# A change to a kernel

A Trainium2 kernel in raw Bass. Each change is traced through the code before it is run; then its result is given, and at the end why.

## The inputs

From the reference program:

~~~python
D_MODEL = 1024
BATCH = 1
SEQ = 512
DEPTH = 2
N_EVEN = (DEPTH + 1) // 2
N_ODD = DEPTH // 2
MLA_HEADS = 8
MLA_Q_RANK = 384
MLA_KV_RANK = 256
MLA_NOPE = 64
MLA_ROPE = 32
MLA_V = 64
MLA_QK = MLA_NOPE + MLA_ROPE
Q_BLOCK = 128
RET_HEADS = 8
RET_DK = 64
RET_DV = 64
RET_CHUNK = 128
RET_DECAY_BASE = 5.0
GLA_HEADS = 4
GLA_DK = 128
GLA_DV = 256
GLA_GATE_RANK = 16
GLA_TAU = 16.0
GLA_CHUNK = 64
D_FF = 2816
CONV_W = 3
ROPE_THETA = 10000.0
EPS = 1e-6
EVEN_SPLIT = (MLA_Q_RANK, MLA_KV_RANK, MLA_ROPE,
              RET_HEADS * RET_DK, RET_HEADS * RET_DK, RET_HEADS * RET_DV, RET_HEADS * RET_DV)
EVEN_IN = MLA_Q_RANK + MLA_KV_RANK + MLA_ROPE + 2 * RET_HEADS * RET_DK + 2 * RET_HEADS * RET_DV
EVEN_OUT = MLA_HEADS * MLA_V + RET_HEADS * RET_DV
ODD_SPLIT = (GLA_HEADS * GLA_DK, GLA_HEADS * GLA_DK, GLA_HEADS * GLA_DV, GLA_HEADS * GLA_DV,
             GLA_GATE_RANK, GLA_GATE_RANK)
ODD_OUT = GLA_HEADS * GLA_DV
D_MIX = D_MODEL
FOX_HEADS = 8
N_GROUPS = 4
def setup_inputs(seed=0):
    out = dict(first_inputs(seed))
    for name, value in second_inputs(seed + 1).items():
        if name != "x":
            out[name + "_2"] = value
    return out
def setup_inputs(seed=0):
    import zlib
    import numpy as np
    out = dict(_drawn_inputs(seed))
    spreads = {}
    factors = {'mla_q_norm': 8.0,
     'mla_kv_norm': 8.0,
     'mla_q_head_norm': 8.0,
     'mla_k_head_norm': 8.0,
     'ret_out_norm': 13.175,
     'gla_b_gate_fwd': 2.996,
     'gla_b_gate_bwd': 3.142,
     'gla_out_norm': 12.255,
     'ffn_conv_b': 2.75,
     's5_a_re_2': 64.0,
     's5_a_im_2': 31.928,
     's5_log_dt_2': 36.304,
     's5_b_re_2': 45.888,
     's5_b_im_2': 49.872,
     's5_c_re_2': 48.296,
     's5_c_im_2': 51.496,
     's5_b_glu_2': 200.0,
     'mlstm_conv_b_2': 48.455,
     'mlstm_i_bias_2': 64.0,
     'moe_b_group_2': 27.109,
     'moe_b_expert_2': 27.149,
     'ffn_norm': 4.205}
    for name, (base, spread) in spreads.items():
        noise = np.random.default_rng([zlib.crc32(name.encode()), seed]).standard_normal(out[name].shape)
        drawn = base * np.exp(spread * noise) if base else spread * noise
        out[name] = jnp.asarray(drawn.astype(out[name].dtype))
    for name, factor in factors.items():
        out[name] = (out[name] * factor).astype(out[name].dtype)
    return out
~~~

## The kernel

This version passes the check below. Parts that the changes do not touch are left out, as marked.

~~~python
from contextlib import ExitStack
import numpy as np
import concourse.bass as bass
from concourse import mybir
ALU = mybir.AluOpType
ACT = mybir.ActivationFunctionType
F32 = mybir.dt.float32
F16 = mybir.dt.float16
U32 = mybir.dt.uint32
I32 = mybir.dt.int32
AX = mybir.AxisListType.X
MUL, ADD, SUB, MAX, MIN = ALU.mult, ALU.add, ALU.subtract, ALU.max, ALU.min
S = 512
D = 1024
KT = 8
# ... lines 16 to 69 left out
    def up(self, *event):
        self.n += 1
        self.at[event] = self.n
        return self.sem, 1
# ... lines 74 to 79 left out
    def past(self, *event):
        return self.sem, self.at[event]
# ... lines 82 to 84 left out
    def past(self, *event):
        return self.sem, 0
# ... lines 87 to 94 left out
    def wait_ge(self, sem, value):
        if self.seen.get(id(sem), 0) < value:
            self.seen[id(sem)] = value
            self.e.wait_ge(sem, value)
class Parts:
    def __init__(self, hi, lo, inv, sig, tag, inv_at, hi_sig=None):
        self.hi, self.lo, self.inv, self.sig, self.tag, self.inv_at = hi, lo, inv, sig, tag, inv_at
# ... lines 102 to 106 left out
class Kernel:
# ... lines 108 to 121 left out
        self.PB = [ctx.enter_context(nc.psum_tensor(f"PB{i}", [128, S], F32)) for i in range(8)]
# ... lines 123 to 125 left out
        self.wide8 = self.wide.rearrange("p (t s) -> p t s", t=8)
# ... lines 127 to 144 left out
    def t(self, i, p0=0, p1=128):
        return self.T[p0:p1, i, :]
# ... lines 147 to 149 left out
    def cst(self, name, p=128, a=0, n=None):
        c, w = CST[name]
        n = w if n is None else n
        return self.csts[0:p, c + a:c + a + n]
# ... lines 154 to 160 left out
        lo = [self.WS[:, j, 1, n * q:n * q + n] for q in range(4)]
# ... lines 162 to 210 left out
def dve_scale(k, e, w, i):
    if i >= len(CHUNKS):
        return
    _, ar, tot, s, inv, tmp = k.split_cols(i)
# ... lines 215 to 231 left out
    _, raw, hi, lo = k.quarters(i)
# ... lines 233 to 251 left out
def dve_tile_scale(k, e, w, name, t, act):
    i, _ = place(name, t)
    _, _, _, _, inv, _ = k.split_cols(i)
# ... lines 255 to 371 left out
        e.scalar_tensor_tensor(lo[i], src, k.sc[:, 40:41], hi[i], MUL, SUB).then_inc(*v.up("lo", tag, i))
# ... lines 373 to 410 left out
def dve_added(k, e, w, stage, then, t):
    v, a = k.s(f"dve_{stage}"), k.s(f"act_{stage}")
    i = t - 1
    if then in ("rms", "mean") and 1 <= i < ADDED:
# ... lines 415 to 421 left out
        first = k.x[0] if then == "mean" and i == 1 else src[0]
# ... lines 423 to 483 left out
def even0_tiles(k):
    class At:
# ... lines 486 to 506 left out
        rows = [k.flat(22 + 2 * j, 24 + 2 * j, 768) for j in range(4)]
        kT, v, qT = [k.t(i) for i in range(8)], [k.t(8 + i) for i in range(4)], [k.t(34 + i) for i in range(8)]
        prob = [[k.wide8[:, 3 * u + i, :] for i in range(3)] for u in range(2)]
        probT = [[k.t(17), k.t(18)], [k.t(20), k.t(21)]]
# ... lines 511 to 521 left out
def even0_pe(k, e, w):
    m, p, a, v, g = even0_tiles(k), k.s("pe_even0"), k.s("act_even0"), k.s("dve_even0"), k.s("pool_even0")
    PB = k.PB
# ... lines 525 to 567 left out
    def value(s):
        j, i = s % 4, s // 4
        for u in range(2):
            w.wait_ge(*v.past("weigh", 2 * i + u, j))
        if s == 0:
            w.wait_ge(*a.past("rstd", "cq"))
        if i >= 2 and j == 0:
            w.wait_ge(*a.past("ret_out", i - 2))
        for u in range(2):
            h = 2 * i + u
            e.matmul(PB[4 + i % 2][64 * u:64 * u + 64, :], m.rv[j][:, 64 * h:64 * h + 64], m.st[2 * (s % 2) + u], start=j == 0,
                     stop=j == 3, skip_group_check=True).then_inc(*p.up("ret_value", h, j))
# ... lines 580 to 714 left out
def even0_act(k, e, w):
    m, p, a, v, g = even0_tiles(k), k.s("pe_even0"), k.s("act_even0"), k.s("dve_even0"), k.s("pool_even0")
    PB, H = k.PB, k.h
# ... lines 718 to 830 left out
    def prob(n, u):
# ... lines 832 to 908 left out
def even0_dve(k, e, w):
    m, p, a, v, g = even0_tiles(k), k.s("pe_even0"), k.s("act_even0"), k.s("dve_even0"), k.s("pool_even0")
    PB, H = k.PB, k.h
# ... lines 912 to 917 left out
        e.scalar_tensor_tensor(k.as_lo[i], m.h0[i], k.sc[:, 64:65], k.as_hi[i], MUL, SUB).then_inc(*v.up("lo", "norm", i))
# ... lines 919 to 1089 left out
    def share(n, u):
        w.wait_ge(*a.past("prob", n, u))
        e.reciprocal(m.den[u][n % 2], m.den[u][n % 2]).then_inc(*v.up("inv", n, u))
        w.wait_ge(*v.now())
        e.tensor_scalar(m.prob[u][n % 3], m.prob[u][n % 3], m.den[u][n % 2], None, MUL).then_inc(*v.up("share", n, u))
# ... lines 1095 to 1098 left out
        e.tensor_copy(m.probT[1][n % 2], PB[1][:, :]).then_inc(*v.up("turn", n))
# ... lines 1100 to 1145 left out
def ffn_at(k, layer):
    class At:
        stage, before = f"ffn{layer}", ("even0", "odd0")[layer]
        up, down = f"w_up{layer}", f"w_down{layer}"
# ... lines 1150 to 1153 left out
        s, inv = (k.sc[:, 40:41], k.sc[:, 88:89]), (k.sc[:, 41:42], k.sc[:, 89:90])
        hi = [k.t(i).bitcast(F16)[:, 0:S] for i in range(FF)]
        lo = [k.t(i).bitcast(F16)[:, S:2 * S] for i in range(FF)]
# ... lines 1157 to 1168 left out
def s5_pe(k, e, w, t):
# ... lines 1170 to 1182 left out
    if t == S5_KERN:
        w.wait_ge(*v.past("s5_out", 3))
        w.wait_ge(*a.past("s5_turn", 0))
        for c in range(4):
            for z in range(2):
                for q in range(4):
                    st = 32 * (4 * c + q)
                    out = k.PB[4][32 * q:32 * q + 32, 128 * c:128 * c + 128].rearrange("p (j o) -> p j o", j=4)
                    x = e.matmul(out, z5.bb[z][:, st:st + 32], z5.out4[z][:, :, st:st + 32], start=z == 0, stop=z == 1,
                                 skip_group_check=True)
# ... lines 1193 to 1397 left out
def ffn_act(k, e, w, layer):
# ... lines 1399 to 1409 left out
    def hi(i):
        g = int(i >= EARLY)
        w.wait_ge(*v.past("inv", "hid", g))
# ... lines 1413 to 1439 left out
def ffn_dve(k, e, w, layer):
# ... lines 1441 to 1449 left out
    def total(g):
        a0, a1 = ((0, EARLY), (EARLY, FF))[g]
        w.wait_ge(*k.s("act_junk").past(m.stage, "hid", a1 - 1))
        if g:
            w.wait_ge(*v.past("inv", "hid", 0))
# ... lines 1455 to 1460 left out
        e.scalar_tensor_tensor(m.lo[i], m.hid[i], m.s[int(i >= EARLY)], m.hi[i], MUL, SUB).then_inc(*v.up("lo", "hid", i))
# ... lines 1462 to 1501 left out
def dve_down(k, e, w, m):
    v = k.s(f"dve_{m.stage}")
    for t in range(8):
        dve_ahead(k, e, w, m.down, t, m.parts)
        i, out = place(m.down, t)[0], k.x[t]
        _, _, _, _, inv, _ = k.split_cols(i)
        late = k.sc[:, 36 + i % 4:37 + i % 4]
        w.wait_ge(*v.past("inv", "hid", 1))
        e.tensor_tensor(late, inv, m.inv[1], MUL).then_inc(*v.up("late", t))
# ... lines 1511 to 1538 left out
        hi, lo = [x.bitcast(F16)[:, 0:S] for x in gr], [x.bitcast(F16)[:, S:2 * S] for x in gr]
# ... lines 1540 to 1546 left out
def gla_state_past(h, n):
    back = 1 if h < 2 else 2
# ... lines 1549 to 1551 left out
    return k.PB[b[0 if q in (1, 2) else 1]][:, 256 * (q // 2):256 * (q // 2) + 256]
# ... lines 1553 to 1571 left out
def odd0_pe(k, e, w):
    m, p, a, v, g = odd0_at(k), k.s("pe_odd0"), k.s("act_odd0"), k.s("dve_odd0"), k.s("pool_odd0")
    PB = k.PB
# ... lines 1575 to 1635 left out
    def state(h, n):
        for d in range(2):
# ... lines 1638 to 1640 left out
            elif (h, n) == (2, 1):
                w.wait_ge(*v.past("inv", "mix"))
# ... lines 1643 to 1645 left out
        for d in range(2):
            c = n if d == 0 else 7 - n
            r0, q = 64 * (c % 2), c // 2
            e.matmul(PB[gla_state(h, n, d)][:, 0:256], m.kc[h][d][r0:r0 + 64, 128 * q:128 * q + 128],
                     m.gv[r0:r0 + 64, q, 256 * h:256 * h + 256], start=True, stop=True, skip_group_check=True).then_inc(
                *p.up("state", h, n, d))
    def inter(h, n):
# ... lines 1653 to 1655 left out
        for d in range(2):
            c = n if d == 0 else 7 - n
            r0, q = 64 * (c % 2), c // 2
            e.matmul(gla_out(k, h, q)[r0:r0 + 64, :], m.qb[h][d][:, 64 * c:64 * c + 64], m.sst[d][(n + 1) % 2], start=False,
                     stop=False, skip_group_check=True).then_inc(*p.up("inter", h, n, d))
    def back(h):
        w.wait_ge(*a.past("on", h, 3))
        for i in range(2):
            for q in range(4):
                o = 256 * q + 128 * i
                x = e.transpose(gla_back(k, h, i)[:, 128 * q:128 * q + 128], m.on[:, o:o + 128], k.cst("ident"))
            x.then_inc(*p.up("back", h, i))
    for h in range(4):
        intra(h)
        for n in range(8):
# ... lines 1671 to 1677 left out
            if (h, n) == (1, 6):
# ... lines 1679 to 1681 left out
                e.matmul(PB[0][:, 0:1], k.cst("ones"), k.small[:, 288:289], start=True, stop=True).then_inc(*p.up("bound"))
# ... lines 1683 to 1711 left out
def odd0_act(k, e, w):
    m, p, a, v, g = odd0_at(k), k.s("pe_odd0"), k.s("act_odd0"), k.s("dve_odd0"), k.s("pool_odd0")
    PB, H = k.PB, k.h
# ... lines 1715 to 1717 left out
    def gate(h, s, d):
# ... lines 1719 to 1747 left out
        if s == 7:
            w.wait_ge(*p.past("T", h, d))
            e.activation(m.kc[h][d], PB[tb][:, :], ACT.Copy).then_inc(*a.up("kdn", h, d))
# ... lines 1751 to 1776 left out
    def normed_rows(h):
# ... lines 1778 to 1782 left out
        if h:
            w.wait_ge(*p.past("back", h - 1, 1))
        for q in range(4):
            e.activation(m.on[:, 256 * q:256 * q + 256], gla_out(k, h, q), ACT.Copy, scale=m.ss[h % 2][:, q:q + 1]).then_inc(
# ... lines 1787 to 1791 left out
    def head_hi(h):
        w.wait_ge(*v.past("inv", "mix"))
# ... lines 1794 to 1813 left out
def odd0_dve(k, e, w):
    m, p, a, v, g = odd0_at(k), k.s("pe_odd0"), k.s("act_odd0"), k.s("dve_odd0"), k.s("pool_odd0")
    PB, H = k.PB, k.h
# ... lines 1817 to 1863 left out
    def head_out(h, i):
        w.wait_ge(*p.past("back", h, i))
# ... lines 1866 to 1873 left out
        e.scalar_tensor_tensor(m.lo[i], H[i], k.sc[:, 40:41], m.hi[i], MUL, SUB).then_inc(*v.up("lo", "mix", i))
    for h in range(4):
        for n in range(8):
# ... lines 1877 to 1899 left out
            if (h, n) == (1, 7):
# ... lines 1901 to 1903 left out
                scale_of(e, w, v, k.small[:, 289:290], 19, k.sc[:, 40:41], k.sc[:, 41:42], k.small[:, 290:291], "inv", "mix")
# ... lines 1905 to 1957 left out
def pe_layernorm(k, e, w, layer):
# ... lines 1959 to 1965 left out
    for i in range(KT):
        w.wait_ge(*a.past("ln_square", i))
        e.matmul(k.PB[1][:, :], k.cst("ones"), k.t(36 + i % 2), start=i == 0, stop=i == KT - 1).then_inc(*p.up("ln_sum", i))
    for n in range(2):
        for j in range(4):
            x = e.matmul(k.PB[7][32 * j:32 * j + 32, :], m.gwr[:, 4 * n + j, :], k.x[4 * n + j], start=n == 0, stop=n == 1,
                         skip_group_check=True)
# ... lines 1973 to 1977 left out
def act_layernorm(k, e, w, layer):
# ... lines 1979 to 1981 left out
    e.activation(k.t(39), k.PB[3][:, :], ACT.Copy, scale=1.0 / D).then_inc(*a.up("ln_mean"))
# ... lines 1983 to 1989 left out
def dve_layernorm(k, e, w, layer):
# ... lines 1991 to 1993 left out
    e.tensor_reduce(m.fold, k.cst("ident").rearrange("p (j e) -> p e j", j=4), AX, ADD).then_inc(*v.up("fold"))
# ... lines 1995 to 2005 left out
def pool_layernorm(k, e, w, layer, *done):
    m, stage = moe_at(k, layer), MIXER[layer]
    a, v, p, g = (k.s(f"{n}_{stage}") for n in ("act", "dve", "pe", "pool"))
    for event in done:
        w.wait_ge(*event)
    row = 2 * layer
    e.dma_start(k.T[:, 47, 0:160], k.ins[f"w_route{layer}"]).then_inc(*k.s("in_route").dma(layer))
    e.iota(m.slot.bitcast(I32), [[1, S]], base=0, channel_multiplier=0).then_inc(*g.up("slot_int"))
    w.wait_ge(*g.now())
    e.tensor_copy(m.slot, m.slot.bitcast(I32)).then_inc(*g.up("slot"))
    e.iota(m.num.bitcast(I32), [[1, NE]], base=0, channel_multiplier=0).then_inc(*g.up("num_int"))
    e.iota(m.tok.bitcast(I32), [[128, 4]], base=0, channel_multiplier=1).then_inc(*g.up("tok_int"))
    e.memset(m.fresh, 1.0).then_inc(*g.up("fresh", 0))
    e.memset(m.fresh64, 1.0).then_inc(*g.up("fresh", 1))
    e.memset(m.one16, 1.0).then_inc(*g.up("one16"))
    e.memset(m.gwr, 0.0).then_inc(*g.up("gain_route_zero"))
    e.memset(m.xT[0][0:64, :], 0.0).then_inc(*g.up("zero"))
    w.wait_ge(*g.now())
    e.tensor_copy(m.num, m.num.bitcast(I32)).then_inc(*g.up("num_copy"))
    e.tensor_copy(m.tok, m.tok.bitcast(I32)).then_inc(*g.up("tok"))
    e.memset(by4(m.fresh)[:, :, 0:1], 0.0).then_inc(*g.up("fresh", 2))
    e.memset(by4(m.fresh64)[:, :, 0:1], 0.0).then_inc(*g.up("fresh", 3))
    w.wait_ge(*g.now())
    e.tensor_scalar(m.tok16, m.tok, -2048.0, None, ADD).then_inc(*g.up("tok16"))
    e.tensor_scalar(m.own, m.num, 64.0, -1.0, MUL, ADD).then_inc(*g.up("own"))
    e.dma_start(k.out_d[layer][64 * NU - 64:64 * NU, :], m.xT[0][0:64, :]).then_inc(*k.s("out_zero").dma(layer))
    w.wait_ge(*k.s("in_route").past(layer))
    e.tensor_tensor(m.gwr[:, :, 0:20], m.wr, k.col("lng", 8 * row, n=8).unsqueeze(2).to_broadcast([128, 8, 20]), MUL).then_inc(
        *g.up("gain_route"))
    w.wait_ge(*a.past("ln_rstd"))
    w.wait_ge(*p.past("parts"))
    for i in range(4, KT):
        e.tensor_tensor(k.x[i], k.x[i], k.t(38), MUL).then_inc(*g.up("ln_scale", i))
def even1_at(k):
    class At:
        fq, fk = [k.t(i) for i in range(4)], [k.t(4 + i) for i in range(4)]
        vv = [k.t(8 + i) for i in range(4)]
        u = [k.t(i) for i in range(16, 20)]
        cum, c, t2, one = (k.t(i, 0, 8) for i in (20, 26, 27, 41))
# ... lines 2045 to 2052 stand in the diff
        mix = k.h
        s, undo = [k.sc[:, 88 + i:89 + i] for i in range(2)], [k.sc[:, 90 + i:91 + i] for i in range(2)]
        sums, totals, tmp = (k.small[:, a:a + 2] for a in (288, 290, 292))
        hi = [k.t(i).bitcast(F16)[:, 0:S] for i in (36, 37, 39)] + k.as_hi[3:]
        lo = [k.t(i).bitcast(F16)[:, S:2 * S] for i in (36, 37, 39)] + k.as_lo[3:]
    sig = k.s("dve_even1")
    At.glu = Parts(k.as_hi, k.as_lo, At.undo[0], sig, "y", sig.past("inv", "mix"))
    At.parts = Parts(At.hi, At.lo, At.undo[1], sig, "mix", sig.past("inv", "mix"))
    return At
def s5_at(k):
    class At:
# ... lines 2064 to 2075 left out
        kern = k.t(39)
        turn = [(k.t(21), k.t(22)), (k.t(28), k.t(33)), (k.t(12), k.t(13)), (k.t(23), k.t(40))]
# ... lines 2078 to 2089 stand in the diff
    n = 4 * h + i - 3
    return (n // 4, n % 4) if n >= 0 else None
# ... lines 2092 to 2097 left out
def even1_sp(k, e, w):
# ... lines 2099 to 2103 left out
    for h in range(8):
# ... lines 2105 to 2109 left out
        j, r = h % 2, slice(64 * (h % 2), 64 * (h % 2) + 64)
# ... lines 2111 to 2113 left out
        e.dma_start(m.kT[j][0:64, :], m.fk[h // 2][r, :]).then_inc(*k.s(f"in_head{j}").dma(h, "k"))
        e.dma_start(m.kT[j][64:65, :], m.cum[h:h + 1, :]).then_inc(*k.s(f"in_head{j}").dma(h))
# ... lines 2116 to 2122 stand in the diff
def even1_pe(k, e, w):
    m, z5 = even1_at(k), s5_at(k)
    p, a, v, g = k.s("pe_even1"), k.s("act_even1"), k.s("dve_even1"), k.s("pool_even1")
    PB = k.PB
# ... lines 2127 to 2136 left out
    def drive(z):
        if z:
            for q in range(4):
                w.wait_ge(*(v if q % 2 else a).past("s5_x", 0, q))
# ... lines 2141 to 2143 left out
        for c in range(4):
            for s in range(4):
                for q in range(4):
                    rows = slice(32 * q, 32 * q + 32)
                    x = e.matmul(PB[4 + q][:, 128 * c:128 * c + 128], z5.driveT[z][s][rows, 128 * c:128 * c + 128],
                                 m.u[c][rows, 128 * s:128 * s + 128], start=s == 0, stop=s == 3)
        x.then_inc(*p.up("s5_x", z))
# ... lines 2151 to 2159 left out
    def score(h, i):
        b, n = PB[fox_score_bank(h, i)], 128 * i + 128
        w.wait_ge(*k.s(f"in_head{h % 2}").past(h))
        if fox_score_past(h, i):
            w.wait_ge(*a.past("prob", *fox_score_past(h, i)))
        else:
            w.wait_ge(*a.past("rows", 3))
        e.matmul(b[:, 0:n], m.qT[h % 2][0:65, 128 * i:n], m.kT[h % 2][0:65, 0:n], start=True, stop=False, skip_group_check=True)
# ... lines 2168 to 2199 stand in the diff
            for q in range(4):
                rows = slice(32 * q, 32 * q + 32)
                o = 128 * c + 32 * j
                e.matmul(PB[7][rows, 128 * j:S], z5.kern[rows, o:o + 32], m.u[c][rows, 0:S - 128 * j], start=j == 0, stop=False,
                         skip_group_check=True)
        for t in range(4):
            for z in range(2):
                for q in range(4):
                    rows, st = slice(32 * q, 32 * q + 32), 32 * (4 * c + q)
                    w.wait_ge(*v.past("s5_state", q))
                    x = e.matmul(PB[7][rows, 128 * t + 1:128 * t + 128], z5.out[z][t + 1][:, st:st + 32],
                                 z5.w[z][q][:, 128 * c:128 * c + 127], start=False, stop=t == 3 and z == 1, skip_group_check=True)
        x.then_inc(*p.up("observe", c))
    def gate(t):
        if t == 3:
            w.wait_ge(*a.past("glu_gate", 0))
        else:
            w.wait_ge(*v.past("y", 3))
            w.wait_ge(*a.past("prob", 7, 3))
        pe_tile(k, e, w, "w_glu", t, m.glu, PB[GLU_BANKS[t]][:, :], t == 0)
# ... lines 2220 to 2255 stand in the diff
            e.matmul(bank, wh[:, q, c, :], act.lo[c], start=False, stop=False)
            x = e.matmul(bank, wl[:, q, c, :], act.hi[c], start=False, stop=n == KT - 1)
# ... lines 2258 to 2262 left out
def even1_act(k, e, w):
    m, z5 = even1_at(k), s5_at(k)
    p, a, v, g = k.s("pe_even1"), k.s("act_even1"), k.s("dve_even1"), k.s("pool_even1")
    PB = k.PB
# ... lines 2267 to 2275 left out
    def s5_x(z):
        for q in (0, 2):
            w.wait_ge(*p.past("s5_x", z))
            e.activation(z5.w[z][q], PB[4 + q][:, :], ACT.Copy).then_inc(*a.up("s5_x", z, q))
    def grow(i):
        w.wait_ge(*v.past("lo", "x", KT - 1))
        w.wait_ge(*p.past("fox_f"))
        for j in (i, i + 1):
            e.activation(k.x[j], k.x[j], ACT.Copy, scale=ALPHA).then_inc(*a.up("grow", j))
# ... lines 2285 to 2294 left out
    s5_x(0)
    for t in range(4, 8):
# ... lines 2297 to 2300 left out
        if t == 4:
            s5_x(1)
# ... lines 2303 to 2311 left out
    for q in range(4):
        act_ahead(k, e, w, "w_in_even_2", 12 + q)
        sc = act_evac(k, e, w, "w_in_even_2", 12, q)
        e.activation(m.vv[q], PB[q][:, :], ACT.Identity, scale=sc).then_inc(*a.up("rows", q))
        act_square(k, e, w, out, q)
        if q:
            w.wait_ge(*a.past("rows", q - 1))
            act_square_sum(k, e, w, 3 + q, m.vv[q - 1], "even1", "v", q - 1)
    def prob(h, i):
# ... lines 2321 to 2324 left out
        if h >= 2 and i == 0:
            w.wait_ge(*v.past("inv", h - 2))
        e.activation(m.prob[i][:, 0:n], PB[fox_score_bank(h, i)][:, 0:n], ACT.Exp, scale=-1.0,
# ... lines 2328 to 2342 stand in the diff
    def hi(c):
        if c < 3:
            w.wait_ge(*p.past("observe", 3))
# ... lines 2346 to 2349 left out
        w.wait_ge(*(v.past("glu", c - 4) if c >= 4 else a.past("back", c)))
        e.activation(m.hi[c], m.mix[c], ACT.Identity, scale=m.s[1]).then_inc(*a.up("hi", "mix", c))
    for i in range(4):
# ... lines 2353 to 2364 stand in the diff
                w.wait_ge(*a.past("gelu", i))
                act_square_sum(k, e, w, i, m.ys[i], "even1", "y", i)
            if h == 6:
                w.wait_ge(*v.past("inv", "mix"))
                e.activation(k.as_hi[i], m.ys[i], ACT.Identity, scale=m.s[0]).then_inc(*a.up("hi", "y", i))
        if h == 4:
# ... lines 2371 to 2378 stand in the diff
        sc = act_evac(k, e, w, "w_glu", t)
        e.activation(m.gate[t], PB[GLU_BANKS[t]][:, :], ACT.Sigmoid, scale=sc, bias=k.col("b_glu", t)).then_inc(
# ... lines 2381 to 2385 left out
    back(3)
# ... lines 2387 to 2389 left out
def even1_dve(k, e, w):
    m, z5 = even1_at(k), s5_at(k)
    p, a, v, g = k.s("pe_even1"), k.s("act_even1"), k.s("dve_even1"), k.s("pool_even1")
    PB = k.PB
# ... lines 2394 to 2400 left out
    def s5_x(z):
        for q in (1, 3):
            w.wait_ge(*p.past("s5_x", z))
            e.tensor_copy(z5.w[z][q], PB[4 + q][:, :]).then_inc(*v.up("s5_x", z, q))
    def rotate(q, what, back):
# ... lines 2406 to 2415 left out
        e.tensor_tensor(ur, ur, y, SUB if back else ADD).then_inc(*v.up(what, q, 4))
        w.wait_ge(*v.past(what, q, 3))
        e.tensor_tensor(ui, ui, x, ADD if back else SUB).then_inc(*v.up(what, q))
    def state_in(q):
        w.wait_ge(*a.past("sines", q))
        w.wait_ge(*(v if q % 2 else a).past("s5_x", 1, q))
        rotate(q, "state_in", False)
    def states(q):
        w.wait_ge(*v.past("state_in", q))
        for z in range(2):
            x = z5.w[z][q]
            for c in range(4):
                cc, st = slice(128 * c, 128 * c + 128), 4 * c + q
                mag = z5.mag4[:, st:st + 1].to_broadcast([128, 128])
                e.tensor_tensor_scan(x[:, cc], mag, x[:, cc], 0.0, MUL, ADD).then_inc(*v.up("scan", q, z, c))
        rotate(q, "s5_state", True)
    def angle(q):
        co, si = z5.turn[q]
        w.wait_ge(*k.s("dve_ffn1").past("s5_f4"))
        e.tensor_tensor(by_step(si), k.cst("ramp").unsqueeze(1).to_broadcast([128, 4, 128]),
# ... lines 2436 to 2447 left out
    s5_x(0)
# ... lines 2449 to 2458 left out
    s5_x(1)
    for t in range(5, 16):
        dve_ahead(k, e, w, "w_in_even_2", t, act)
        if t in (5, 7, 10, 12):
            state_in((5, 7, 10, 12).index(t))
        if t in (6, 8, 11, 13):
            states((6, 8, 11, 13).index(t))
    def top(h, i):
        n = 128 * i + 128
        w.wait_ge(*p.past("score", h, i))
        if h >= 2 and i == 0:
            w.wait_ge(*a.past("prob", h - 2, 3))
        e.tensor_reduce(m.low[h % 2][:, i:i + 1], PB[fox_score_bank(h, i)][:, 0:n], AX, MIN).then_inc(*v.up("top", h, i))
    def seen(c):
        w.wait_ge(*p.past("observe", c))
        e.scalar_tensor_tensor(m.ys[c].rearrange("p (c s) -> p s c", s=4), m.u[c].rearrange("p (s c) -> p s c", s=4),
# ... lines 2475 to 2493 stand in the diff
        e.tensor_tensor(m.mix[4 + t], m.ys[t], m.gate[t], MUL).then_inc(*v.up("glu", t))
    def glu_scale():
        w.wait_ge(*g.past("total", "mix"))
        scale_of(e, w, v, m.totals, 18, k.sc[:, 88:90], k.sc[:, 90:92], m.tmp, "inv", "mix")
        i = place("w_glu", 0)[0]
        _, _, _, _, inv, _ = k.split_cols(i)
        w.wait_ge(*k.s("dve_split").past("scale", i))
        w.wait_ge(*v.past("inv", "mix"))
        e.tensor_tensor(k.tile_scale(i), inv, m.glu.inv, MUL).then_inc(*k.s("dve_split").up("sc", i))
    def glu_lo(c):
        w.wait_ge(*a.past("hi", "y", c))
        e.scalar_tensor_tensor(k.as_lo[c], m.ys[c], m.s[0], k.as_hi[c], MUL, SUB).then_inc(*v.up("lo", "y", c))
    def lo(c):
        w.wait_ge(*a.past("hi", "mix", c))
        e.scalar_tensor_tensor(m.lo[c], m.mix[c], m.s[1], m.hi[c], MUL, SUB).then_inc(*v.up("lo", "mix", c))
    for i in range(4):
# ... lines 2510 to 2519 stand in the diff
            if h == 6:
                glu_scale() if i == 0 else glu_lo(i - 1)
            if h == 7 and i < 3:
# ... lines 2523 to 2529 stand in the diff
            dve_scale(k, e, w, out)
        if h == 6:
# ... lines 2532 to 2542 left out
def even1_pool(k, e, w):
# ... lines 2544 to 2552 left out
    pool_ahead(k, e, w, "w_in_even_2", range(16))
    pool_sum(k, e, w, place("w_out_even_2", 0)[0])
# ... lines 2555 to 2561 stand in the diff
IDS_AFTER = {1: 3, 3: 1, 5: 2}
MIXER = ("even1", "odd1")
# ... lines 2564 to 2620 left out
        before = k.T[:, 46, 384:448].rearrange("p (q e) -> p q e", q=4)
# ... lines 2622 to 2669 left out
def moe_pe(k, e, w, layer):
    m = moe_at(k, layer)
    p, a, v, g = (k.s(f"{n}_{m.stage}") for n in ("pe", "act", "dve", "pool"))
    PB = k.PB
    def row(q, half):
        if half:
            w.wait_ge(*a.past("row", q, 0))
        for i in range(4):
            w.wait_ge(*a.past("x_in", 4 * half + i))
            x = e.transpose(PB[q][:, 128 * i:128 * i + 128], k.x[4 * half + i][:, 128 * q:128 * q + 128], k.cst("ident"))
# ... lines 2680 to 2683 left out
    e.matmul(m.upto, k.cst("causal"), m.both.rearrange("p q e -> p (q e)"), start=True, stop=False, skip_group_check=True)
    w.wait_ge(*v.past("before", 3))
    e.matmul(m.upto[:, 16:64], k.cst("ones"), m.before[:, 0:3, :].rearrange("p q e -> p (q e)"), start=False, stop=True,
             skip_group_check=True)
    e.matmul(m.all_, k.cst("ones"), m.before[:, 3, :], start=True, stop=True, skip_group_check=True).then_inc(*p.up("count"))
    for q in range(4):
        row(q, 1)
    def ids(r, b0, b1):
        w.wait_ge(*v.past("match", r, 7, 128 if b1 - b0 == 1 else S))
        for b in range(b0, b1):
            c = 128 * (b - 4 * r)
            for i in range(8):
                x = e.matmul(PB[7][:, b:b + 1], m.onehot[:, i, c:c + 128], m.tok16[:, i % 4:i % 4 + 1], start=i == 0,
                             stop=i == 7, skip_group_check=True)
        x.then_inc(*p.up("ids", b1))
    def turn(b):
        w.wait_ge(*k.s(f"in_x{b % 2}").past(layer, b))
        for half in range(2):
            if b:
                w.wait_ge(*(v if half else a).past("turn", b - 1))
            else:
                w.wait_ge(*a.past("row", 3, 1))
            for i in range(4):
                c = 512 * half + 128 * i
                x = e.transpose(PB[half][:, 128 * i:128 * i + 128], m.xg[b % 2][:, c:c + 128], k.cst("ident"))
            x.then_inc(*p.up("turn", b, half))
# ... lines 2710 to 2722 left out
    def turn_hid_lone():
# ... lines 2724 to 2726 left out
        e.transpose(PB[4][:, 0:128], m.hid[b % 2][:, 0:128], k.cst("ident")).then_inc(*p.up("turn_hid", b))
    def down_lone():
# ... lines 2729 to 2733 left out
        for c in range(2):
            for u in range(2):
                r, n = slice(64 * u, 64 * u + 64), 1024 * c + 512 * u
                x = e.matmul(PB[5][r, :], m.hT[b % 2][:, 64 * c:64 * c + 64], m.dn[s][:, n:n + 512], start=c == 0, stop=c == 1,
                             skip_group_check=True)
# ... lines 2739 to 2741 left out
    def up(b):
        for u in range(2):
            w.wait_ge(*k.s(f"in_up{slot(b, u)}" if experts(b) else f"in_more_up{slot(b, u)}").past(layer, b))
        w.wait_ge(*a.past("turn", b))
        w.wait_ge(*v.past("turn", b))
        if b >= 2:
            w.wait_ge(*v.past("hid", b - 2))
        for c in range(KT):
            for u in range(2):
                r = slice(64 * u, 64 * u + 64)
                x = e.matmul(PB[2 + b % 2][r, :], m.xT[b % 2][:, 128 * c + 64 * u:128 * c + 64 * u + 64],
                             m.gu[slot(b, u)][:, 512 * c:512 * c + 512], start=c == 0, stop=c == KT - 1,
                             skip_group_check=True)
        x.then_inc(*p.up("up", b))
# ... lines 2756 to 2806 left out
    for q in range(4):
# ... lines 2808 to 2810 left out
        for i in range(KT):
            e.transpose(PB[i][:, 128 * q:128 * q + 128], m.z[q][:, 128 * i:128 * i + 128], k.cst("ident")).then_inc(
                *p.up("out", q, i))
def moe_act(k, e, w, layer):
    m = moe_at(k, layer)
    p, a, v, g = (k.s(f"{n}_{m.stage}") for n in ("pe", "act", "dve", "pool"))
    PB = k.PB
    for half in range(2):
# ... lines 2819 to 2822 left out
        for q in range(4):
            w.wait_ge(*p.past("row", q, half))
            e.activation(m.xrow[:, q, 512 * half:512 * half + 512], PB[q][:, :], ACT.Copy).then_inc(*a.up("row", q, half))
# ... lines 2826 to 2830 left out
    def turn(b):
        w.wait_ge(*p.past("turn", b, 0))
        if b >= 2:
            w.wait_ge(*p.past("up", b - 2))
        else:
            w.wait_ge(*k.s("out_zero").past(layer))
        e.activation(m.xT[b % 2][:, 0:512], PB[0][:, :], ACT.Copy).then_inc(*a.up("turn", b))
    def down(b):
# ... lines 2839 to 2841 left out
        e.activation(m.yst[b % 2][:, 0:512], PB[5][:, :], ACT.Copy).then_inc(*a.up("down", b))
# ... lines 2843 to 2847 left out
    def down_lone():
        w.wait_ge(*p.past("down", LONE))
        w.wait_ge(*k.s(f"out_y{LONE % 2}").past(layer, LONE - 2))
        e.activation(m.yst[LONE % 2][0:64, 0:512], PB[5][0:64, :], ACT.Copy).then_inc(*a.up("down", LONE))
# ... lines 2852 to 2867 left out
    for q in range(4):
# ... lines 2869 to 2871 left out
        e.activation(m.neg[:, q:q + 1], m.mu[:, q:q + 1], ACT.Copy, scale=-1.0 / D).then_inc(*a.up("mean", q))
# ... lines 2873 to 2890 left out
def moe_dve(k, e, w, layer):
    m = moe_at(k, layer)
    p, a, v, g = (k.s(f"{n}_{m.stage}") for n in ("pe", "act", "dve", "pool"))
    PB = k.PB
    def wide(a, n=4):
        return a.unsqueeze(2).to_broadcast([128, 4, n])
    def first(n, src, mx, eq, cum, fresh):
# ... lines 2898 to 2905 left out
        e.scalar_tensor_tensor(flat, cum, 1.0, flat, ALU.is_equal, MUL).then_inc(*v.up("first", n))
# ... lines 2907 to 2924 left out
    e.tensor_tensor(m.before[:, 1, :], m.both[:, 0, :], m.both[:, 1, :], ADD).then_inc(*v.up("before", 1))
    e.tensor_copy(m.before[:, 0, :], m.both[:, 0, :]).then_inc(*v.up("before", 0))
    w.wait_ge(*v.now())
    e.tensor_tensor(m.before[:, 2, :], m.before[:, 1, :], m.both[:, 2, :], ADD).then_inc(*v.up("before", 2))
    w.wait_ge(*v.now())
    e.tensor_tensor(m.before[:, 3, :], m.before[:, 2, :], m.both[:, 3, :], ADD).then_inc(*v.up("before", 3))
# ... lines 2931 to 2979 left out
    def turn(b):
        w.wait_ge(*p.past("turn", b, 1))
        if b >= 2:
            w.wait_ge(*p.past("up", b - 2))
        else:
            w.wait_ge(*k.s("out_zero").past(layer))
        e.tensor_copy(m.xT[b % 2][:, 512:1024], PB[1][:, :]).then_inc(*v.up("turn", b))
# ... lines 2987 to 3115 left out
def odd1_at(k):
    class At:
        qk = [k.t(i) for i in range(16)]
        vv = k.T[:, 16:24, :].rearrange("p (q a) b -> p q (a b)", q=4)
# ... lines 3120 to 3131 left out
        rows = (20, 12)
# ... lines 3133 to 3145 left out
def odd1_pe(k, e, w):
    m, p, a, v, g = odd1_at(k), k.s("pe_odd1"), k.s("act_odd1"), k.s("dve_odd1"), k.s("pool_odd1")
    PB = k.PB
# ... lines 3149 to 3172 left out
        h, lo = n // 4, 128 * (n % 4)
# ... lines 3174 to 3179 left out
    def value(n):
        h, j = n // 4, n % 4
        lo, st, b = 128 * j, m.st[j - 1] if j else m.acc[h % 2], PB[3 + h % 2]
        w.wait_ge(*v.past("score", n))
        if j == 0 and h >= 2:
            w.wait_ge(*v.past("num", h - 2))
        if n == 0:
            w.wait_ge(*v.past("ac"))
            w.wait_ge(*a.past("z"))
        e.matmul(b[:, lo:S], m.vv[:, j, 128 * h:128 * h + 128], st[:, lo:S], start=j == 0, stop=j == 3,
                 skip_group_check=True).then_inc(*p.up("value", n))
    def den(n):
# ... lines 3192 to 3198 left out
        e.matmul(PB[5][0:n_rows, 0:128], k.cst("oh20", 128, 19 - r, n_rows), m.acc[h % 2][:, 128 * j:128 * j + 128],
                 start=r == 0, stop=r == n_rows - 1, skip_group_check=True).then_inc(*p.up("den", n))
# ... lines 3201 to 3229 left out
def odd1_act(k, e, w):
    m, p, a, v, g = odd1_at(k), k.s("pe_odd1"), k.s("act_odd1"), k.s("dve_odd1"), k.s("pool_odd1")
    PB, name = k.PB, "w_in_odd_2"
# ... lines 3233 to 3249 left out
    for n in range(2):
        for q in range(4):
            act_ahead(k, e, w, name, 16 + 4 * n + q)
            sc = act_evac(k, e, w, name, 16 + 4 * n, q)
            e.activation(m.vv[:, q, 512 * n:512 * n + 512], PB[q][:, :], ACT.Identity, scale=sc).then_inc(*a.up("v", n, q))
# ... lines 3255 to 3264 left out
    def den(g):
        w.wait_ge(*p.past("den", 31 if g else 4 * EARLY_HEADS - 1))
        e.activation(m.den[g], PB[5][0:m.rows[g], 0:128], ACT.Abs).then_inc(*a.up("den", g))
# ... lines 3268 to 3270 left out
    for n in range(32):
        h, j, d = n // 4, n % 4, m.dd[n % 3]
        lo, mid = 128 * j, 128 * j + 128
# ... lines 3274 to 3283 left out
        if j == 3:
            e.activation(k.x[h], k.x[h], ACT.Copy, scale=ALPHA).then_inc(*a.up("grow", h))
# ... lines 3286 to 3295 left out
def odd1_dve(k, e, w):
    m, p, a, v, g = odd1_at(k), k.s("pe_odd1"), k.s("act_odd1"), k.s("dve_odd1"), k.s("pool_odd1")
    PB, name = k.PB, "w_in_odd_2"
# ... lines 3299 to 3318 left out
    e.tensor_scalar(m.mask, k.cst("causal"), -NEVER, NEVER, MUL, ADD).then_inc(*v.up("mask"))
# ... lines 3320 to 3344 left out
        lo = 128 * j
# ... lines 3346 to 3349 left out
    def score(n):
        h, j = n // 4, n % 4
        lo = 128 * j
# ... lines 3353 to 3356 left out
        if j and h:
            w.wait_ge(*p.past("value", n - 4))
# ... lines 3359 to 3361 left out
    def add(n):
        h, j = n // 4, n % 4
        lo = 128 * j
        w.wait_ge(*p.past("value", 4 * h))
# ... lines 3366 to 3620 left out
    cut = np.cumsum([0, 384, 256, 32, 512, 512, 512, 512])
# ... lines 3622 to 3636 left out
        up = a["ffn_w_up"][l]
# ... lines 3638 to 3641 left out
        up = np.concatenate([a["moe_w_gate_2"][l], a["moe_w_up_2"][l]], 2).reshape(16, 8, 128, 512)
# ... lines 3643 to 3679 left out
~~~

## The check

Each version is built for the chip and then run in the instruction-level simulator with its race detector on. The run must end, and the outputs must be finite and agree with the reference within bounds. A version can fail by a data race, a semaphore race, a deadlock, NaN or inf, wrong values, a read of memory that it has not written, or a refusal by the build. The simulator fills memory that was never written with NaN and refuses most reads of bytes that still belong to an earlier tile.

## Change 1, to the kernel above

~~~diff
--- before.py
+++ after.py
@@ -2045,8 +2045,8 @@
         wf = k.wf[:, :].rearrange("p (k e) -> p k e", k=8)
         qsc = k.sc[:, 42:43]
         qT, kT = [k.t(24), k.t(25)], [k.t(26), k.t(27)]
-        prob, probT = [k.wide8[:, i, :] for i in (2, 3, 6, 7)], [k.t(12), k.t(13)]
-        rows = [k.t(i) for i in (23, 41, 38, 40)]
+        prob = [k.wide8[:, i, :] for i in (2, 3, 6, 7)]
+        kept, probT = [k.t(i) for i in (23, 41, 38, 40)], [k.t(12), k.t(13)]
         low, den, inv = ([k.small[:, a + 4 * i:a + 4 * i + 4] for i in range(2)] for a in (224, 248, 312))
         ys = [k.t(14), k.t(15), k.t(21), k.t(22)]
         gate = u
@@ -2078,12 +2078,23 @@
         scr = k.t(14), k.t(15)
         w = [[k.t(42 + q) for q in range(4)], [k.t(46 + q) for q in range(4)]]
     return At
-FOX_SCORE, FOX_TURN, FOX_OUT, FOX_BACK = (0, 1, 3), (2, 6), (4, 5), 7
+FOX_SCORE, FOX_TURN, FOX_OUT = (0, 1, 3), (2, 6), (4, 5)
 GLU_BANKS = (0, 1, 3, 0)
-DVE_TURNS = (2, 3, 4, 5, 6, 7)
 OBSERVE = {0: 0, 1: 1, 2: 2, 3: 3}
-FOX_BACKS = {5: 0, 6: 2}
 MIX_ORDER = (0, 1, 2, 4, 5, 6, 7, 3)
+def fox_turned(m, h, i):
+    return m.probT[i % 2] if h % 2 else m.kept[i]
+def fox_turn_on_act(h, i):
+    return h < 2 or i == 3
+def fox_turned_past(a, v, h, i):
+    return (a if fox_turn_on_act(h, i) else v).past("turn", h, i)
+def fox_turn_free(p, v, h, i):
+    t = h // 2
+    if h < 2:
+        return v.past("s5_state", 3) if h == 0 or i < 2 else p.past("value", 0, i - 2)
+    if h % 2 == 0:
+        return p.past("value", t - 1, i)
+    return p.past("value", t, i - 2) if i >= 2 else p.past("value", t - 1, i + 2)
 def fox_score_bank(h, i):
     return FOX_SCORE[(4 * h + i) % 3]
 def fox_score_past(h, i):
@@ -2116,7 +2127,7 @@
     sp_ahead(k, e, w, "w_glu", range(4))
     w.wait_ge(*k.s("pe_tile").past("w_glu", 3))
     w.wait_ge(*k.s("dve_even1").past("glu", 3))
-    w.wait_ge(*p.past("back", 3))
+    w.wait_ge(*p.past("value", 3, 3))
     sp_moe_weights(k, e, w, 0)
     sp_ahead(k, e, w, "w_out_even_2", range(4))
     sp_moe_fourth(k, e, w, 0)
@@ -2168,32 +2179,27 @@
         e.matmul(b[:, 128 * i:n], k.cst("nident"), k.cst("maskn"), start=False, stop=True, skip_group_check=True).then_inc(
             *p.up("score", h, i))
     def turn(h, i):
-        w.wait_ge(*a.past("prob", h, i))
+        w.wait_ge(*v.past("share", h, i))
         if h == 0 and i < 2:
             w.wait_ge(*a.past("s5_x", 1, 2))
             w.wait_ge(*a.past("rows", 3))
         else:
-            o = (h, i - 2) if i >= 2 else (h - 1, i + 2)
-            w.wait_ge(*(v if o[0] in DVE_TURNS else a).past("turn", *o))
+            w.wait_ge(*fox_turned_past(a, v, *((h, i - 2) if i >= 2 else (h - 1, i + 2))))
         for j in range(i + 1):
             x = e.transpose(PB[FOX_TURN[i % 2]][:, 128 * j:128 * j + 128], m.prob[i][:, 128 * j:128 * j + 128],
                             k.cst("ident"))
         x.then_inc(*p.up("turn", h, i))
-    def value(h, i):
-        w.wait_ge(*(v if h in DVE_TURNS else a).past("turn", h, i))
+    def value(t, i):
+        w.wait_ge(*fox_turned_past(a, v, 2 * t, i))
+        w.wait_ge(*fox_turned_past(a, v, 2 * t + 1, i))
         if i == 0:
-            w.wait_ge(*(v.past("divide", h - 2) if h >= 2 else (v if h else a).past("s5_x", 1, h)))
-        o = 64 * i
+            w.wait_ge(*(a.past("back", t - 2) if t >= 2 else (v if t else a).past("s5_x", 1, t)))
         for j in range(i + 1):
-            x = e.matmul(PB[FOX_OUT[h % 2]][:, o:o + 64], m.probT[i % 2][:, 128 * j:128 * j + 128], m.vv[j][:, 64 * h:64 * h + 64],
-                         start=j == 0, stop=j == i, skip_group_check=True)
-        x.then_inc(*p.up("value", h, i))
-    def back(t):
-        w.wait_ge(*v.past("divide", 2 * t + 1))
-        w.wait_ge(*(a.past("back", t - 1) if t else v.past("y", 3)))
-        for i in range(4):
-            x = e.transpose(PB[FOX_BACK][:, 128 * i:128 * i + 128], m.rows[i][:, 128 * t:128 * t + 128], k.cst("ident"))
-        x.then_inc(*p.up("back", t))
+            for h in (2 * t, 2 * t + 1):
+                r = slice(64 * (h % 2), 64 * (h % 2) + 64)
+                x = e.matmul(PB[FOX_OUT[t % 2]][r, 128 * i:128 * i + 128], m.vv[j][:, 64 * h:64 * h + 64],
+                             fox_turned(m, h, i)[:, 128 * j:128 * j + 128], start=j == 0, stop=j == i, skip_group_check=True)
+        x.then_inc(*p.up("value", t, i))
     def observe(c):
         w.wait_ge(*v.past(*(("y", c - 1) if c else ("s5_x", 1, 3))))
         for j in range(4):
@@ -2220,36 +2226,31 @@
     for i in range(4):
         score(0, i)
     for h in range(8):
-        if h == 6:
-            back(1)
         for i in range(4):
             if h < 7:
                 score(h + 1, i)
             turn(h, i)
             if h == 7:
                 gate(i)
-            if i:
-                value(h, i - 1)
-        if h in FOX_BACKS:
-            back(FOX_BACKS[h])
-        value(h, 3)
+            if h % 2 and i:
+                value(h // 2, i - 1)
+        if h % 2:
+            value(h // 2, 3)
         if h in OBSERVE:
             observe(OBSERVE[h])
     def free(bank):
         if bank in FOX_OUT:
-            w.wait_ge(*v.past("divide", 6 + FOX_OUT.index(bank)))
+            w.wait_ge(*a.past("back", 2 + FOX_OUT.index(bank)))
         elif bank in FOX_TURN:
-            w.wait_ge(*v.past("turn", 7, 3))
+            w.wait_ge(*fox_turned_past(a, v, 7, 2))
+            w.wait_ge(*fox_turned_past(a, v, 7, 3))
         else:
-            w.wait_ge(*a.past("back", 3))
             w.wait_ge(*a.past("glu_gate", 3))
     def tile(k, e, w, name, t, act, bank, first):
         i, q = place(name, t)
         wh, wl = k.weights(i)
         w.wait_ge(*k.s("dve_split").past("lo", i, 3))
         for n, c in enumerate(MIX_ORDER):
-            if first and n == 4:
-                back(3)
             if first:
                 w.wait_ge(*act.ready(c))
             e.matmul(bank, wh[:, q, c, :], act.hi[c], start=n == 0, stop=False)
@@ -2328,15 +2329,13 @@
                      bias=m.low[h % 2][:, i:i + 1], accum_out=m.den[h % 2][:, i:i + 1]).then_inc(*a.up("prob", h, i))
     def turn(h, i):
         w.wait_ge(*p.past("turn", h, i))
-        if h or i >= 2:
-            w.wait_ge(*p.past("value", *((h, i - 2) if i >= 2 else (h - 1, i + 2))))
-        else:
-            w.wait_ge(*v.past("s5_state", 2))
+        w.wait_ge(*fox_turn_free(p, v, h, i))
         n = 128 * i + 128
-        e.activation(m.probT[i % 2][:, 0:n], PB[FOX_TURN[i % 2]][:, 0:n], ACT.Copy).then_inc(*a.up("turn", h, i))
+        e.activation(fox_turned(m, h, i)[:, 0:n], PB[FOX_TURN[i % 2]][:, 0:n], ACT.Copy).then_inc(*a.up("turn", h, i))
     def back(t):
-        w.wait_ge(*p.past("back", t))
-        e.activation(m.mix[t], PB[FOX_BACK][:, :], ACT.Copy).then_inc(*a.up("back", t))
+        w.wait_ge(*p.past("value", t, 3))
+        w.wait_ge(*p.past("observe", 3))
+        e.activation(m.mix[t], PB[FOX_OUT[t % 2]][:, :], ACT.Copy).then_inc(*a.up("back", t))
     def gelu(i):
         w.wait_ge(*v.past("y", i))
         e.activation(m.ys[i], m.ys[i], ACT.Gelu_apprx_tanh).then_inc(*a.up("gelu", i))
@@ -2353,12 +2352,14 @@
         prob(0, i)
     act_square_sum(k, e, w, 7, m.vv[3], "even1", "v", 3)
     for h in range(7):
-        if h == 6:
-            back(1)
         for i in range(4):
-            if h not in DVE_TURNS:
+            if h < 2:
                 turn(h, i)
             prob(h + 1, i)
+            if h >= 2 and i == 3:
+                turn(h, 3)
+            if h >= 4 and i == 1:
+                back(h - 4)
             if h == 1:
                 act_hi_quarter(k, e, w, out, i)
             if h == 5:
@@ -2371,8 +2372,7 @@
             for i in range(4):
                 gelu(i)
             e.preload_act_table_set(LN_EXP)
-        if h in FOX_BACKS:
-            back(FOX_BACKS[h])
+    turn(7, 3)
     for c in range(3):
         hi(c)
     for t in range(4):
@@ -2475,19 +2475,17 @@
                                k.col("s5_d", c), PB[7][:, :].rearrange("p (s c) -> p s c", s=4), MUL, ADD).then_inc(*v.up("y", c))
     def turn(h, i):
         w.wait_ge(*p.past("turn", h, i))
-        w.wait_ge(*p.past("value", *((h, i - 2) if i >= 2 else (h - 1, i + 2))))
+        w.wait_ge(*fox_turn_free(p, v, h, i))
         n = 128 * i + 128
-        e.tensor_copy(m.probT[i % 2][:, 0:n], PB[FOX_TURN[i % 2]][:, 0:n]).then_inc(*v.up("turn", h, i))
-    def divide(h):
+        e.tensor_copy(fox_turned(m, h, i)[:, 0:n], PB[FOX_TURN[i % 2]][:, 0:n]).then_inc(*v.up("turn", h, i))
+    def inverse(h):
         j = h % 2
         w.wait_ge(*a.past("prob", h, 3))
         e.reciprocal(m.inv[j], m.den[j]).then_inc(*v.up("inv", h))
         w.wait_ge(*v.now())
-        w.wait_ge(*p.past("value", h, 3))
-        for i in range(4):
-            o = 64 * i
-            e.tensor_scalar(m.rows[i][:, 64 * h:64 * h + 64], PB[FOX_OUT[j]][:, o:o + 64], m.inv[j][:, i:i + 1], None,
-                            MUL).then_inc(*v.up("divide", h))
+    def share(h, i):
+        n = 128 * i + 128
+        e.tensor_scalar(m.prob[i][:, 0:n], m.prob[i][:, 0:n], m.inv[h % 2][:, i:i + 1], None, MUL).then_inc(*v.up("share", h, i))
     def glu(t):
         w.wait_ge(*a.past("glu_gate", t))
         w.wait_ge(*p.past("observe", 3))
@@ -2510,10 +2508,14 @@
         top(0, i)
     out = place("w_out_even_2", 0)[0]
     for h in range(8):
+        inverse(h)
+        share(h, 0)
         for i in range(4):
             if h < 7:
                 top(h + 1, i)
-            if h in DVE_TURNS:
+            if i < 3:
+                share(h, i + 1)
+            if not fox_turn_on_act(h, i):
                 turn(h, i)
             if h == 2:
                 dve_lo_quarter(k, e, w, out, i)
@@ -2523,7 +2525,6 @@
                 lo(i)
             if h == 7 and i:
                 glu(i - 1)
-        divide(h)
         if h in OBSERVE:
             seen(OBSERVE[h])
         if h == 0:
@@ -2555,7 +2556,7 @@
     w.wait_ge(*v.past("sum", "mix"))
     e.partition_all_reduce(m.totals, m.sums, 128, bass.bass_isa.ReduceOp.add).then_inc(*g.up("total", "mix"))
     pool_ahead(k, e, w, "w_out_even_2", range(8))
-    pool_layernorm(k, e, w, 0, p.past("back", 3), v.past("lo", "mix", KT - 1))
+    pool_layernorm(k, e, w, 0, p.past("value", 3, 3), v.past("lo", "mix", KT - 1))
 NE, NU, NB = 16, 32, 16
 ORDER = (0, 1, 2, 15, 3, 4, 14, 5, 6, 13, 7, 8, 12, 9, 11, 10)
 LONE = 3
~~~

### Trace

1. The diff in order.
 - `even1_at`: `rows` is gone and `kept` takes t23, t41, t38, t40; `probT` stays t12, t13.
 - Constants and helpers: `FOX_BACK`, `DVE_TURNS` and `FOX_BACKS` go; `fox_turned`, `fox_turn_on_act`, `fox_turned_past` and `fox_turn_free` come.
 - SP and Pool: the wait on `back 3` becomes `value 3,3`.
 - PE: `turn` waits for `share`; `value(t, i)` writes both heads of a pair, transposed, into banks 4 and 5; PE `back` goes; `free` changes.
 - ACT: `turn` for heads 0 and 1, and for i = 3 of the others; `back(t)` reads bank 4 or 5; `turn(7, 3)` is placed before the `hi` calls.
 - DVE: `divide` becomes `inverse` and `share`; its turns are h >= 2 with i < 3.

2. Shapes of the new `value`. The stationary operand is `m.vv[j][:, 64h:64h+64]`, 128 keys by 64; the moving operand is 128 keys by 128 queries. The output is 64 partitions at 0 or 64 by 128 columns, so bank t%2 holds features by tokens, which is what `m.mix[t]` takes. At i = 3 the columns are 384 to 511. All of it fits one 2 KiB bank.

3. Do the interleaved groups of heads 2t and 2t+1 clear each other? The Trainium skill's PSUM page gives the zero region as the bank times the written quadrants. Rows 0-63 and 64-127 share no quadrant. Within one head, group i is finished before group i+1 starts, and only bits are cleared. No loss.

4. Buffer reuse. `kept[i]` is rewritten for h = 2 after `value(0, i)`, and for h = 6 after `value(2, i)`. `probT[0]` at (1,2) waits for `value(0,0)`; at (3,0) it waits for `value(0,2)`. Heads 0 and 1 first wait for `s5_state 3`, which covers `z5.turn` entries t12, t13, t23, t40. These reuses are ordered.

5. Bank reuse. `value(2,0)` waits for `a.past("back", 0)`. ACT issues `back(0)` at h = 4, i = 1, after `value 0,3` and `observe 3`; PE issues both by the end of h = 3. `value(3,0)` waits for `back(1)`, issued at h = 5. `value(0,0)` and `value(1,0)` wait for the `s5_x` evacuations of banks 4 and 5. Clean.

6. First trip of the handshake, h = 0. DVE issues `top(0, 0..3)`, then `inverse(0)` after `prob 0,3`, then `share(0,0)`. PE issues `score(1,0)` and then `turn(0,0)`, which waits for `share 0,0`. ACT `turn(0,0)` waits for PE and for `s5_state 3`, already in the DVE stream. ACT `prob(1,0)` needs `top(1,0)`, which DVE issues next. Progress holds.

7. Middle trip, h = 5. DVE issues `share(5,0)`, `top(6,0)`, `share(5,1)`, `turn(5,0)`. PE's `turn(5,1)` is followed by `value(2,0)`, which needs the turned (4,0) and (5,0), both DVE, and `back 0`. DVE `turn(5,2)` waits for `value(2,0)`, which depends on nothing later in DVE. ACT `turn(5,3)` comes after `prob(6,3)`; PE's `turn(5,3)` waits for `share(5,3)`, issued on DVE at i = 2. The line between that matters here is whatever else DVE does in the loop, which is examined for h = 7 next.

8. Last trip on DVE, h = 7. The stream begins `inverse(7)`, `share(7,0)`. At i = 0, `top` is skipped, `if i < 3: share(h, i + 1)` gives `share(7,1)`, and `turn(7,0)` follows. Next stand `if h == 7 and i < 3:` and directly under it `lo(i)`, so `lo(0)` comes at i = 0. Only at i = 1 does `share(7,2)` come, and only at i = 2 `share(7,3)`.

9. What does `lo(0)` need? Its first line is `w.wait_ge(*a.past("hi", "mix", 0))`. That event is raised by `hi(0)` on ACT, in `for c in range(3): hi(c)`. The new ACT text puts `turn(7, 3)` immediately before that loop. Each engine's stream is processed in order, so `hi(0)` cannot issue until ACT's wait in `turn(7,3)` is met.

10. What does ACT `turn(7,3)` need? `w.wait_ge(*p.past("turn", 7, 3))`. PE's `turn(7,3)` starts with `w.wait_ge(*v.past("share", 7, 3))`. By step 8 `share(7,3)` lies in the DVE stream behind `lo(0)`. The chain is DVE `lo(0)` -> ACT `hi(0)` -> ACT `turn(7,3)` -> PE `turn(7,3)` -> DVE `share(7,3)` -> behind DVE `lo(0)`. It closes on itself.

11. Can a line open the ring? An earlier ACT `hi(0)` would do so, but the printed ACT loop's `hi` calls at h = 6 are on `k.as_hi`, event `("hi", "y", i)`, while the mix ones start after the loop. The `seen` cache in `wait_ge` skips a wait only when an equal or higher value was already waited for; PE has no earlier DVE wait that could exceed `share 7,3` without itself blocking. ACT needs the PE count of `turn 7,3`, and its earlier waits, such as `value 2,3` in `back(2)`, are on lower counts. None opens it.

12. Why the kernel before did not stall: its DVE did all turns of head 7, and PE's `turn` waited only for `prob 7,i`, finished in ACT's h = 6 trip. ACT could go straight to `hi(0)`. The new share dependency together with ACT's `turn(7,3)` creates the ring. `glu(0)` at i = 1 on DVE, waiting for `glu_gate 0` which ACT issues after the `hi` calls, forms a second ring of the same form ahead of `share(7,3)`.

13. Weighing. Values, banks and reuse traced clean. The ring of step 10 is fixed by program order alone and holds on every schedule, before any final output of this stage. The forecast is that the run stops with DVE, ACT and PE waiting on each other in head 7.

Verdict before the run: it deadlocks (chance of passing: 3 in 100).

### Result

The version deadlocked.

~~~text
DeadlockException: Deadlock detected!
simulate(): machine quiescent with 60 timeline(s) still parked — deadlock:
  core 0 I-13676: parked on SemWait { wait: SyncWait { sync_type: semaphore, id: 119, ant_name: Some("pe_even1"), wait_mode: sem_ge_imm, wait_value: Some(85), wait_reg: None }, receive_overhead_ns: 8 }
  core 0 I-18027: parked on SemWait { wait: SyncWait { sync_type: semaphore, id: 120, ant_name: Some("act_even1"), wait_mode: sem_ge_imm, wait_value: Some(109), wait_reg: None }, receive_overhead_ns: 7 }
[cut]
~~~

## Trying a fix

Step 10 of the trace found this ring, and step 12 its second branch through `glu(0)`. Counting the printed events, `pe_even1` 85 fits ACT's wait for `turn 7,3`; `act_even1` 109 is likely DVE's for `hi mix 0`. ACT must issue `hi(0)` and gate 0 before `turn(7, 3)`.

~~~diff
--- before.py
+++ after.py
@@ -2373,8 +2373,9 @@
                 gelu(i)
             e.preload_act_table_set(LN_EXP)
-    turn(7, 3)
     for c in range(3):
         hi(c)
     for t in range(4):
+        if t == 3:
+            turn(7, 3)
         sc = act_evac(k, e, w, "w_glu", t)
         e.activation(m.gate[t], PB[GLU_BANKS[t]][:, :], ACT.Sigmoid, scale=sc, bias=k.col("b_glu", t)).then_inc(
~~~

`hi(0)` to `hi(2)` and gates 0 to 2 now precede ACT's turn, so DVE can pass `lo(0)`, `lo(1)` and `glu(0)` and reach `share(7,3)`. PE issues its turn before `gate(3)`, and `value(3,1)` needs only earlier turns. `value(3,3)` and `free` still wait for the turn. The left-out lines of the gate loop and a race in the tail, which no run has reached, remain the risk. Chance of passing: 80 in 100.

The patched version passed the check.

The pass confirms that moving ACT's `turn(7, 3)` to the gate loop's t = 3 opens the ring and that no race follows in the simulator; it was not run on a chip. The patch cures the fault and gives up the early turn: `value(3, 3)` now follows gate 2. DVE's `lo` and `glu` could move behind head 7's loop instead.

"ACT must issue `hi(0)` and gate 0" is too narrow: `lo(1)` also precedes `share(7, 3)`, so `hi(1)` is needed, and that DVE move would also serve. The printed PE increments up to `turn 7,3` sum to 84; reaching 85 guesses that the left-out `fox_f` is the one more.

## Why change 1 failed

The deciding rule is the code's program order plus its waits: an engine cannot raise an event that stands behind a wait which depends on that event. The Trainium skill's page on debugging hangs lists an unsatisfiable set of semaphore waits as a cause of a hang, so a chip would likely hang too. In the kernel before, PE's turn waited for `prob` with no share, and DVE did head 7's turns.

The trace in hindsight. Steps 8 to 10 decided it and hold. In step 12 the word "only" is loose, since the old PE `turn` also waited for the evacuation of an earlier turn from its bank. Step 12's second ring through `glu(0)` is real but stands behind `lo(0)`, so it is not met first; the patched version lacks it, because ACT now issues gates 0 to 2 before `turn(7, 3)`. Step 6 rested on left-out lines for what ACT's `prob(1, 0)` waits for. In step 9 some lines inside `hi` are left out, but the increment of `("hi", "mix", c)` and the order of the calls are printed. The passing run supports, in the simulator, steps 2 to 5 on layout, accumulation, buffers and banks.

To carry over. When a change adds a per-tile step on one engine and leaves the last tile's evacuation on another, follow the last trip: check that nothing the first engine waits for before its last tile sits behind that evacuation in the other engine's stream.
